# A change to a kernel

A Trainium2 kernel in raw Bass. Each change is traced through the code before it is run; then its result is given, and at the end why.

## The inputs

From the reference program:

~~~python
D_MODEL = 1024
BATCH = 1
SEQ = 256
DEPTH = 2
N_MIXERS = 2
PLE_DIM = 256
FFN_HIDDEN = ((8 * D_MODEL // 3 + 255) // 256) * 256
DA_HEADS = 8
DA_HEAD_DIM = D_MODEL // (2 * DA_HEADS)
Q_BLOCK = 128
NA_HEADS = 16
NA_HEAD_DIM = D_MODEL // NA_HEADS
GRID_W = 64
NA_KR = 8
NA_KC = 16
NORM_EPS = 1e-6
SUBLN_EPS = 1e-5
N_EVEN = (DEPTH + 1) // 2
N_ODD = DEPTH // 2
HEAD_DIM = 64
CONV_W = 3
A_W = D_MODEL // 2
B_W = D_MODEL - A_W
POOL_WINDOWS = (2, 4, 8, 16)
N_POOL = len(POOL_WINDOWS)
POOL_G = B_W // N_POOL
EV_IN_W = 3 * A_W + B_W
MIX_W = A_W + B_W
H_FOX = D_MODEL // (2 * HEAD_DIM)
H_MOBA = D_MODEL // (2 * HEAD_DIM)
H_ATT = H_FOX + H_MOBA
ATT_W = H_ATT * HEAD_DIM
OD_IN_W = 3 * ATT_W + H_FOX
ATTN_SCALE = HEAD_DIM ** -0.5
FOX_Q_BLOCK = 128
MOBA_BLOCK = 256
MOBA_TOPK = 3
MOBA_Q_CHUNK = 32
T5_BUCKETS = 32
T5_MAX_DIST = 128
FORGET_BIAS_INIT = 2.0
D_FF = 2816
RMS_EPS = 1e-6
_drawn_inputs = setup_inputs
def setup_inputs(seed=0):
    out = dict(first_inputs(seed))
    for name, value in second_inputs(seed + 1).items():
        if name != "x":
            out[name + "_2"] = value
    return out
def setup_inputs(seed=0):
    import zlib
    import numpy as np
    out = dict(_drawn_inputs(seed))
    spreads = {}
    factors = {'norm_ple': 5.121,
     'da_lambda_k1': 8.0,
     'da_lambda_q2': 8.0,
     'na_b_qkv': 3.552,
     'ffn_conv_b_2': 7.629}
    for name, (base, spread) in spreads.items():
        noise = np.random.default_rng([zlib.crc32(name.encode()), seed]).standard_normal(out[name].shape)
        drawn = base * np.exp(spread * noise) if base else spread * noise
        out[name] = jnp.asarray(drawn.astype(out[name].dtype))
    for name, factor in factors.items():
        out[name] = (out[name] * factor).astype(out[name].dtype)
    return out
~~~

## The kernel

This version passes the check below. Parts that the changes do not touch are left out, as marked.

~~~python
from contextlib import ExitStack
import numpy as np
import concourse.bass as bass
from concourse import mybir
F32 = mybir.dt.float32
F32R = mybir.dt.float32r
ALU = mybir.AluOpType
ACT = mybir.ActivationFunctionType
X = mybir.AxisListType.X
P = 128
D = 1024
S = 256
KT = D // P
TT = S // P
FFN = 2816
FT = FFN // P
HEADS = 16
PAIRS = HEADS // 2
DH = 64
# ... lines 20 to 23 left out
NEAR = 160
NEAR_AT = 96
RING = 3
# ... lines 27 to 30 left out
COL_CONV = (32, 32 + 3 * FT)
COL_CONVB = (32 + 6 * FT, 32 + 7 * FT)
COL_SUBLN = 32 + 8 * FT
# ... lines 34 to 38 left out
def make_plan():
    plan = []
    for layer in (0, 1):
        plan += [(f"v{layer}", "T", 4), (f"qk{layer}", "F", 8), (f"wo{layer}", "G", 4),
                 (f"ffn{layer}", "F", FT), (f"down{layer}", "D", 12),
                 (f"proj{layer}", "G", 1), (f"gate{layer}", "F", 4)]
    plan += [("ev", "F", 8), ("evout", "G", 4), ("ffn2", "F", FT), ("down2", "D", 12),
             ("v3", "T", 4), ("f3", "F", 1), ("qk3", "F", 8), ("wo3", "G", 4),
             ("ffn3", "F", FT), ("down3", "T", FT // 2)]
    start, at = {}, 0
    for name, kind, n in plan:
        start[name] = at
        at += n
    return plan, start, at
PLAN, START, NCHUNKS = make_plan()
# ... lines 54 to 58 left out
def width(c):
    for name, kind, n in PLAN:
        if START[name] <= c < START[name] + n:
            if name == "f3":
                return KT * F_W
            return 256 * D_TILES[(c - START[name]) % 3] if kind == "D" else CHUNK
FOURS = [name for name, _, _ in PLAN if name[:2] in ("wo", "v0", "v1", "v3") or name in ("evout", "down3")]
# ... lines 66 to 77 left out
UNITS = 2 * PAIRS
SC_BASE = (0, UNITS, 2 * UNITS)
TR_BASE = (0, PAIRS, PAIRS + UNITS)
PV_BASE = (0, PAIRS, 2 * PAIRS)
STEPS = 2 * (8 + 4)
MIX_BASE = {"wo0": 0, "wo1": 8, "evout": 16, "wo3": 19}
ATTENTIONS = (("qk0", "wo0", "v0"), ("qk1", "wo1", "v1"), ("qk3", "wo3", "v3"))
O_BUF, N_BUF = 0, 1
# ... lines 86 to 102 left out
def mixer_kernel(nc, w, cols, consts, evconst, out):
    with ExitStack() as ctx:
        def sb(name, shape, dt=F32, c=ctx):
            return c.enter_context(nc.sbuf_tensor(name, shape, dt))
# ... lines 107 to 113 left out
            xs = [sb(f"x{i}", [P, KT, 2, S], F32R, c) for i in range(2)]
        with ExitStack() as c:
            spare = [sb(f"spare{i}", [P, KT, 2, S], F32, c) for i in range(2)]
        ctx.enter_context(nc.sbuf_tensor("x_region", [P, 2 * KT * 2 * S], F32))
        with ExitStack() as c:
            nab = sb("nab", [P, HEADS, TT * NEAR], F32, c)
            nmask = sb("nmask", [P, TT * NEAR], F32, c)
        with ExitStack() as c:
            t5b = sb("t5b", [P, 8, 384], F32, c)
            fkey = sb("fkey", [P, 8, S], F32, c)
        with ExitStack() as c:
            dist = sb("dist", [P, TT * S], F32, c)
            onrm = sb("onrm", [P, TT, P], F32, c)
            osq = sb("osq", [P, TT, P], F32, c)
        ctx.enter_context(nc.sbuf_tensor("bias_region", [P, HEADS * 6 * GRID_W], F32))
        with ExitStack() as c:
            hid = sb("hid", [P, FT, 2, S], F32R, c)
            gu = sb("gu", [P, RING, 2, S], F32, c)
            acc = sb("acc", [P, RING, S], F32, c)
        with ExitStack() as c:
# ... lines 134 to 140 stand in the diff
        vbias = prob[:, 2:4, :].rearrange("p a b -> p (a b)")
        with ExitStack() as c:
            z = sb("z", [P, 12, S], F32, c)
            pool = sb("pool", [P, 3, 4, 16 + S], F32, c)
            cval = sb("cval", [P, 4, S], F32, c)
# ... lines 146 to 152 stand in the diff
        rst = sb("rst", [P, S])
        ones = sb("ones", [P, P])
        col = sb("col", [P, NCOLS])
        gcol = sb("gcol", [P, 88])
        gmid = sb("gmid", [P, KT])
        gsc = sb("gsc", [P, KT])
        cst = sb("cst", [P, NCONST])
        lamv = sb("lamv", [P, 4, DH])
        tiny = sb("tiny", [P, 16])
        nmax = sb("nmax", [P, UNITS, TT])
        sums = sb("sums", [P, UNITS, TT])
        rsum = sb("rsum", [P, UNITS, TT])
        ostat = sb("ostat", [P, 3, PAIRS, TT])
        half = sb("half", [P, 16])
        fquery = sb("fquery", [P, TT, 8])
        fsum = sb("fsum", [P, 8])
        ps = ctx.enter_context(nc.psum_tensor("ps", [P, 8, 512], F32))
        x0_in = [sem(f"x0_in{p}") for p in range(4)]
        w0_in = [sem(f"w0_in{a}") for a in range(4)]
        w1_in = [sem(f"w1_in{a}") for a in range(2)]
# ... lines 173 to 233 left out
        probT_ok = sem("probT_ok")
        pv_out = sem("pv_out")
# ... lines 236 to 239 left out
        mix_hi = sem("mix_hi")
        mix_lo = sem("mix_lo")
# ... lines 242 to 271 left out
        def bank(b):
            return ps[:, b, :]
# ... lines 274 to 291 left out
        def scaled_pair(p):
            return probT[:, p % 2, :].rearrange("p (k t) -> p k t", k=2)
# ... lines 294 to 296 left out
        def chunk_sources(name, i):
# ... lines 298 to 301 left out
            if KIND[name] == "D":
# ... lines 303 to 311 left out
                r = W[:, col0:col0 + 256].rearrange("(k p) n -> p k n", p=P)
                return [r[:, 0:4, :], r[:, 4:8, :]]
            row = 256 * (EVOUT_ORDER[i] if name in ("evout", "wo3") else i)
            r = W[row:row + 256, :].rearrange("(k p) n -> p k n", p=P)
            return [r[:, 0:1, :], r[:, 1:2, :]]
        def x_source(p):
            return w["x"][2 * p * P:(2 * p + 2) * P, :].rearrange("(k p) t -> p k t", p=P)
        def first_piece(t, q):
            if q < 4:
                return t[:, 0, 512 * q:512 * (q + 1)]
            return t[:, 1, D * (q - 4):D * (q - 3)]
        def chunk_slots(name, i):
            c = START[name] + i
            if KIND[name] in "TG":
                return [slot2(raw, c)[:, a:a + 1, :] for a in range(2)]
            s8 = slot8(raw, c, F_W if name == "f3" else 256)
            n = D_TILES[i % 3] if KIND[name] == "D" else KT
            return [s8[:, 0:n // 2, :], s8[:, n // 2:n, :]]
        EV_ORDER = (6, 7, 2, 3, 4, 5, 0, 1)
        EVOUT_ORDER = (2, 3, 0, 1)
        def qk_tile(name, i):
# ... lines 333 to 338 stand in the diff
            return (turn, jj - n) if jj >= n else (turn - 1, jj - n + RING)
        def ffn_chunks(engine, body):
            for jj in range(RING):
                body(0, jj)
            with engine.Fori(1, FT // RING) as turn:
                for jj in range(RING):
                    body(turn, jj)
            body(FT // RING, 0)
        gfin = spare[0][:, 0:2, :, :].rearrange("p a b t -> p (a b t)")
        def fsq(q):
            return spare[0][:, 4 + q, :, :].rearrange("p b t -> p (b t)")
        def hg_part(q):
            return spare[1][:, q, :, :].rearrange("p b t -> p (b t)")
        def y_part(q):
            return spare[1][:, 4 + q, :, :].rearrange("p b t -> p (b t)")
        def final_rstd(t):
            return fsum[:, 6 + t:7 + t]
        def gu_gate(i):
            return gu[:, i % RING, :, :].rearrange("p a b -> p (a b)")
        block = ctx.enter_context(nc.Block())
        @block.sync
        def _(sp):
# ... lines 361 to 368 left out
            for a in range(4):
                cs = slice((a % 2) * 512, (a % 2 + 1) * 512)
# ... lines 371 to 413 left out
        def _(gp):
# ... lines 415 to 423 left out
            nc.gpsimd.tensor_scalar(gsc[:], fin, D ** -0.5, None, ALU.mult).then_inc(gmid_ok, 1)
# ... lines 425 to 444 left out
            for layer in range(2):
                if layer == 0:
                    for j in range(PAIRS):
# ... lines 448 to 506 left out
        def _(ac):
# ... lines 508 to 512 left out
            def split(c, turn=0):
# ... lines 514 to 519 left out
                nc.scalar.copy(whi[:, c % RING, 0:n], raw[:, c % RING, 0:n]).then_inc(w_hi, 1)
            def split_first(q):
                ac.wait_ge(w0_in[q] if q < 4 else w1_in[q - 4], 16)
                nc.scalar.copy(first_piece(whi, q), first_piece(raw, q)
                               ).then_inc(w_hi if q in (3, 5) else first_hi, 1)
            def split_third():
                ac.wait_ge(w_in[2], 32)
                for kk in range(2):
                    nc.scalar.copy(slot2(whi, 2)[:, kk, :], slot2(raw, 2)[:, kk, :]
# ... lines 529 to 532 left out
            def split_p(layer):
                praw, phi, _ = p_parts(layer)
                ac.wait_ge(p_in, 16 * (layer + 1))
                nc.scalar.copy(phi, praw).then_inc(p_hi, 1)
# ... lines 537 to 542 left out
            def take_x(name, p):
                h_ready(name, p)
                if name == "mix1":
# ... lines 546 to 549 left out
                    nc.scalar.copy(xs[XBUF[name]][:, 2 * p:2 * p + 2, 0, :],
# ... lines 551 to 555 left out
            def squares(name, p):
# ... lines 557 to 564 left out
                nc.scalar.activation(square_tile(p), hpair(p), ACT.Square, scale=D ** -0.5
                                     ).then_inc(sq_ok, 1)
            def pair(name, p):
# ... lines 568 to 574 left out
            def scaled_hi(a, p0):
                for p in range(p0, p0 + 2):
                    ac.wait_ge(xn_ok, 4 * a + p + 1)
                    nc.scalar.copy(xs[N_BUF][:, 2 * p:2 * p + 2, 0, :], scaled_pair(p)
                                   ).then_inc(xn_hi, 1)
            def copy_out(name, i):
                c, at = START[name] + i, qk_tile(name, i)
                ac.wait_ge(w_used, c + 1)
                scale = 0.125 if i % 2 == 0 else 1.0
                if name == "qk0":
                    dst = qkT[:, at:at + 2, :].rearrange("p f t -> p (f t)")
# ... lines 586 to 589 left out
                if name == "qk3":
                    nc.scalar.activation(qkT[:, at:at + 2, :], ps[:, b0:b0 + 2, S:2 * S], ACT.Copy,
                                         scale=scale).then_inc(qk_half, 1)
                    return
                if i == 0:
                    ac.wait_ge(cst_ok, 1)
                for f in range(2):
                    ins = nc.scalar.activation(qkT[:, at + f, :], bank(b0 + f)[:, S:2 * S],
                                               ACT.Identity, bias=pcol(COL_BQK + at + f),
                                               scale=scale)
                ins.then_inc(qk_half, 1)
            def attention(a):
                base, units = SC_BASE[a], UNITS
                qk, wo, _ = ATTENTIONS[a]
                ob = xs[O_BUF]
                def exps(u):
                    ac.wait_ge(max_ok, base + u + 1)
                    for t in range(TT):
                        off, n = span(a, t)
                        ins = nc.scalar.activation(prob[:, u % 4, off:off + n],
                                                   prob[:, u % 4, off:off + n], ACT.Exp,
                                                   bias=nmax[:, u, t:t + 1],
                                                   accum_out=sums[:, u, t:t + 1])
                    ins.then_inc(exp_ok, 1)
# ... lines 614 to 623 stand in the diff
                        ins = nc.scalar.activation(osq[:, t, :], bank(7)[:, t * P:(t + 1) * P],
                                                   ACT.Square, accum_out=ostat[:, 0, j, t:t + 1])
                    ins.then_inc(o_sq, 1)
                def take_o(j):
                    if a == 0:
                        if j == 0:
                            ac.wait_ge(cst_ok, 1)
                        ac.wait_ge(o_tr, j + 1)
                        nc.scalar.activation(ob[:, j, 0, :], bank(7)[:, S:2 * S], ACT.Copy,
                                             scale=pcol(COL_SUBLN)).then_inc(mix_hi, 1)
                    else:
                        ac.wait_ge(pv_out, PV_BASE[a] + j + 1)
                        nc.scalar.copy(ob[:, pair_at(a, j), 0, :], bank(7)[:, 0:S]
                                       ).then_inc(mix_hi, 1)
                for s in range(STEPS):
                    j = (s - 4) // 2
                    if s % 2 == 0:
                        if a == 0 and s >= 8:
                            take_o(j - 2)
                        if a and 0 <= j - 1 < PAIRS:
                            take_T(2 * j - 1)
                        if 0 <= j < PAIRS:
                            exps(2 * j)
                        if a == 0 and 0 <= j - 1 < PAIRS:
# ... lines 648 to 656 stand in the diff
                            take_T(2 * j)
                        if s < 16:
                            copy_out(qk, s // 2)
                        if s < STEPS - 3:
                            split(START[qk] + s // 2 + RING)
                    if s == (STEPS - 2 if a else STEPS - 3):
                        split(last(wo) - 1 + RING)
            def ffn(layer):
                name = f"ffn{layer}"
                conv = layer >= 2
                c0, base = START[name], FT * layer
                def value(jj):
                    return acc[:, jj:jj + 1, :] if conv else gu[:, jj:jj + 1, 0, :]
                def hi(turn, jj):
                    j = RING * turn + jj
                    ac.wait_ge(mul_ok, base + 1 + j)
                    nc.scalar.copy(hid[:, bass.ds(j, 1), 0, :], value(jj)).then_inc(hid_hi, 1)
                def silu(turn, jj):
                    j = RING * turn + jj
                    if conv:
                        ac.wait_ge(conv_ok, FT * (layer - 2) + 1 + j)
                        at = acc[:, jj, :]
                    else:
                        ac.wait_ge(gu_ok, base + 1 + j)
                        at = gu[:, jj, 0, :]
                    nc.scalar.activation(at, at, ACT.Silu).then_inc(silu_ok, 1)
                def chunk(turn, jj):
# ... lines 684 to 686 left out
                    if conv:
# ... lines 688 to 690 left out
                        nc.scalar.copy(gu[:, jj, :, :], ps[:, b0:b0 + 2, S:2 * S]
# ... lines 692 to 708 left out
                    nc.scalar.copy(gu[:, jj, :, :], ps[:, b0:b0 + 2, S:2 * S]
# ... lines 710 to 715 left out
                if conv:
                    silu(FT // RING, 0)
                    hi(FT // RING - 1, RING - 1)
                hi(FT // RING, 0)
            def down(layer, name):
                for i in range(12):
                    if i % 3 == 2:
                        pair(name, i // 3)
                    split(START[f"down{layer}"] + i + RING)
            def final():
                for q in range(4):
# ... lines 727 to 730 left out
                    nc.scalar.activation(fsq(q), bank(q), ACT.Square, scale=D ** -0.5,
# ... lines 732 to 740 left out
            nc.scalar.copy(sums[:, 0, :], ones[:, 0:TT])
# ... lines 742 to 761 left out
            for layer in range(2):
                wo, gate = f"wo{layer}", f"gate{layer}"
# ... lines 764 to 777 left out
                for p in range(4):
                    pair(f"ffn{layer}", p)
                split(last(wo) + RING)
# ... lines 781 to 787 left out
                for i in range(4):
# ... lines 789 to 794 left out
                    if i < 3:
                        split(START[gate] + i + RING)
                        pair(target, i)
# ... lines 798 to 812 left out
            nc.scalar.copy(eb[:, 0:4, 0, :], ya[:]).then_inc(mix_hi, 1)
            splits("evout", 1)
            for p in range(4):
                pair("ffn2", p)
# ... lines 817 to 834 left out
            for p in range(4):
                pair("ffn3", p)
# ... lines 837 to 841 left out
        def _(ve):
# ... lines 843 to 855 left out
            def half_split(c, part):
                ve.wait_ge(w_hi, c + 1)
                n = width(c) // 2
                cs = slice(part * n, (part + 1) * n)
# ... lines 860 to 863 left out
            def split_first(q):
                if q < 2:
                    ve.wait_ge(piece_hi, q + 1)
                elif q in (3, 5):
# ... lines 868 to 890 left out
            def lo_x(name, p):
                n, x = NORM[name], xs[XBUF[name]]
                if name == "mix1":
                    pair = slice(2 * p, 2 * p + 2)
                    ve.wait_ge(x_hi, 8 * n + 2 * p + 2)
                    nc.vector.tensor_tensor(x[:, pair, 1, :], xg[:, pair, :],
                                            x[:, pair, 0, :].bitcast(F32), ALU.subtract
# ... lines 898 to 1025 left out
            def lambdas():
                ve.wait_ge(lam_in, 16)
                for i in range(2):
                    ins = nc.vector.tensor_tensor_reduce(
                        out=onrm[:, 0, i * DH:(i + 1) * DH], in0=lamv[:, 2 * i, :],
# ... lines 1031 to 1062 left out
            def attention(a):
                base, units = SC_BASE[a], UNITS
                qk, wo, _ = ATTENTIONS[a]
                ob = xs[O_BUF]
                def near(row):
                    return row.rearrange("p (t k) -> p t k", t=TT)[:, :, 0:NEAR]
                def bias_max(u):
# ... lines 1070 to 1073 left out
                    elif u >= 4:
# ... lines 1075 to 1082 left out
                    elif a == 1:
# ... lines 1084 to 1103 left out
                    if a < 2:
                        rows = near(pr) if a else pr.rearrange("p (t k) -> p t k", t=TT)
                        ins = nc.vector.tensor_reduce(nmax[:, u, :], rows, X, ALU.max, negate=True)
# ... lines 1107 to 1135 left out
                    else:
                        for t in range(TT):
                            off, n = span(a, t)
                            pr = prob[:, u % 4, off:off + n]
                            ins = nc.vector.tensor_scalar(pr, pr, rsum[:, u, t:t + 1], None,
                                                          ALU.mult)
                    ins.then_inc(prob_ok, 1)
                def norm_o(j):
                    ve.wait_ge(o_rstd, j + 1)
                    if j:
                        ve.wait_ge(o_tr, j)
                    for t in range(TT):
                        ins = nc.vector.tensor_scalar(onrm[:, t, :], bank(7)[:, t * P:(t + 1) * P],
                                                      ostat[:, 2, j, t:t + 1], None, ALU.mult)
                    ins.then_inc(o_norm, 1)
                def lo_out(j):
                    ve.wait_ge(mix_hi, MIX_BASE[wo] + j + 1)
                    if a == 0:
                        ins = nc.vector.scalar_tensor_tensor(
                            out=ob[:, j, 1, :], in0=bank(7)[:, S:2 * S], scalar=pcol(COL_SUBLN),
                            in1=ob[:, j, 0, :].bitcast(F32), op0=ALU.mult, op1=ALU.subtract)
                    else:
                        at = pair_at(a, j)
                        ins = nc.vector.tensor_tensor(ob[:, at, 1, :], bank(7)[:, 0:S],
                                                      ob[:, at, 0, :].bitcast(F32), ALU.subtract)
                    ins.then_inc(mix_lo, 1)
                if a == 1:
                    ve.wait_ge(v_ok, 4 * a + 4)
                    nc.vector.memset(prob[:, :, NEAR:S], 0.0)
                if a == 0:
                    ve.wait_ge(lam_exp, 1)
                    link(nc.vector.tensor_tensor(tiny[:, 5:6], tiny[:, 3:4], tiny[:, 2:3],
                                                 ALU.subtract))
                    link(nc.vector.tensor_scalar(tiny[:, 4:5], tiny[:, 5:6], -LAM_INIT, None,
                                                 ALU.add))
                def add_halves(i):
                    ve.wait_ge(qk_half, 8 * (a - 1) + i + 1)
                    at, b0 = qk_tile(qk, i), 2 * (i % 2)
                    dst = qkT[:, at:at + 2, :]
                    nc.vector.scalar_tensor_tensor(
                        out=dst, in0=ps[:, b0:b0 + 2, 0:S], scalar=0.125 if i % 2 == 0 else 1.0,
                        in1=dst, op0=ALU.mult, op1=ALU.add).then_inc(copied, 1)
                for s in range(STEPS):
                    j = (s - 4) // 2
                    if s % 2 == 0:
                        if 0 <= j < PAIRS:
                            bias_max(2 * j)
# ... lines 1183 to 1194 stand in the diff
                        add_halves(s // 2)
                        if s > 1:
                            half_split(START[qk] + s // 2 - 1 + RING, 1)
                    elif 3 <= s < STEPS - 1:
                        split(START[qk] + s // 2 - 1 + RING)
                    if a == 0 and 0 <= j < PAIRS:
                        normalise(2 * j)
                        normalise(2 * j + 1)
                    if a == 0 and 0 <= j - 1 < PAIRS:
                        norm_o(j - 1)
            def ffn(layer):
                name = f"ffn{layer}"
                conv = layer >= 2
                c0, base = START[name], FT * layer
                def value(jj):
                    return acc[:, jj:jj + 1, :] if conv else gu[:, jj:jj + 1, 0, :]
                def lo(turn, jj):
                    j = RING * turn + jj
                    ve.wait_ge(hid_hi, base + 1 + j)
                    nc.vector.tensor_tensor(hid[:, bass.ds(j, 1), 1, :], value(jj),
                                            hid[:, bass.ds(j, 1), 0, :].bitcast(F32), ALU.subtract
                                            ).then_inc(hid_lo, 1)
                def mul(turn, jj):
                    j = RING * turn + jj
                    ve.wait_ge(silu_ok, base + 1 + j)
                    at = acc[:, jj, :] if conv else gu[:, jj, 0, :]
                    nc.vector.tensor_tensor(at, at, gu[:, jj, 1, :], ALU.mult).then_inc(mul_ok, 1)
                def taps(turn, jj):
# ... lines 1223 to 1225 left out
                    a, n = acc[:, jj, :], FT * (layer - 2) + 1 + j
# ... lines 1227 to 1234 left out
                def chunk(turn, jj):
# ... lines 1236 to 1239 left out
                    n = FT * layer + 1 + j
# ... lines 1241 to 1267 left out
                if conv:
                    taps(FT // RING, 0)
                mul(FT // RING, 0)
                lo(FT // RING - 1, RING - 1)
                lo(FT // RING, 0)
# ... lines 1273 to 1307 left out
            for layer in range(2):
                wo, gate = f"wo{layer}", f"gate{layer}"
                values(layer)
                attention(layer)
                updates(wo, WO_BANKS[wo], f"ffn{layer}")
# ... lines 1313 to 1353 left out
            def pooling():
                link(nc.vector.memset(pool[:, :, :, 0:16], 0.0))
                at = 0
                for level in range(4):
                    n, to = 1 << level, 2 if at == 1 else 1
                    link(nc.vector.tensor_tensor(pool[:, to, level:4, 16:16 + S],
                                                 pool[:, at, level:4, 16:16 + S],
                                                 pool[:, at, level:4, 16 - n:16 - n + S], ALU.add))
                    at = to
# ... lines 1363 to 1379 left out
            def pool_lo(g0):
                ve.wait_ge(mix_hi, MIX_BASE["evout"] + 1 + g0 // 2)
# ... lines 1382 to 1386 left out
                ins.then_inc(mix_lo, 1)
# ... lines 1388 to 1422 left out
            ve.wait_ge(mix_hi, MIX_BASE["evout"] + 3)
            nc.vector.tensor_tensor(eb[:, 0:4, 1, :], ya[:], eb[:, 0:4, 0, :].bitcast(F32),
                                    ALU.subtract).then_inc(mix_lo, 1)
# ... lines 1426 to 1474 left out
        def _(pe):
            mm = nc.tensor.matmul
            def x_ready(name, k):
                pe.wait_ge(x_lo, 8 * NORM[name] + k + 1)
            def sum_squares(name):
                n = NORM[name]
                if n == MID:
                    pe.wait_ge(both_ok, 1)
                    for a, src in enumerate((ssum[:, 0, :], cval[:, 0, :])):
                        for t in range(TT):
                            ins = mm(bank(SS)[:, 2 * a + t:2 * a + t + 1], src[:, t * P:(t + 1) * P],
# ... lines 1486 to 1491 left out
                for t in range(TT):
                    ins = mm(bank(SS)[:, t:t + 1], ssum[:, int(name == "mix1"), t * P:(t + 1) * P],
# ... lines 1494 to 1496 left out
            def spread_r(name):
# ... lines 1498 to 1501 left out
                for s in range(spreads_of(n)):
                    at = 0 if s else S
                    for t in range(TT):
                        ins = nc.tensor.transpose(bank(SS)[:, at + t * P:at + (t + 1) * P],
                                                  sq[:, s, t * P:(t + 1) * P], ident)
                ins.then_inc(r_out, 1)
            def three(dst, hi, lo, x, start, stop):
                mm(dst, hi, x[:, 0, :], start=start, stop=False)
                mm(dst, hi, x[:, 1, :], start=False, stop=False)
                return mm(dst, lo, x[:, 0, :], start=False, stop=stop)
            def times_hi(dst, hi, x, start, stop):
                return mm(dst, hi, x.rearrange("p a t -> p (a t)"), start=start, stop=stop)
            def times_lo(dst, lo, x):
                return mm(dst[:, 0:S], lo, x[:, 0, :], start=False, stop=False)
            def f_both(b, c, x, ready):
                hi, lo = slot8(whi, c), slot8(wlo, c)
                pe.wait_ge(w_lo, c + 1)
                for k in range(KT):
                    ready(k)
                    for f in range(2):
                        cs = slice(f * P, (f + 1) * P)
# ... lines 1523 to 1525 left out
            def f_tile(b, c, f, x, between=None, turn=0):
                hi, lo = slot8(whi, c), slot8(wlo, c)
                pe.wait_ge(w_lo, c + 1 + RING * turn)
                dst, cs = bank(b)[:, f * S:(f + 1) * S], slice(f * P, (f + 1) * P)
# ... lines 1530 to 1536 left out
            def f_chunk(b, c, name, fresh=False, turn=0, middle=None):
# ... lines 1538 to 1546 left out
                for k in range(KT):
                    x_ready(name, k)
                    for f in range(2):
                        cs = slice(f * P, (f + 1) * P)
# ... lines 1551 to 1553 left out
            def f_pair(banks, c, name):
                x = xs[XBUF[name]]
                for k0, k1 in ((0, 4), (4, 6), (6, KT)):
                    for i in range(2):
                        hi, lo = slot8(whi, c + i), slot8(wlo, c + i)
                        pe.wait_ge(w_lo, c + i + 1)
                        for k in range(k0, k1):
                            x_ready(name, k)
                            for f in range(2):
                                cs = slice(f * P, (f + 1) * P)
# ... lines 1564 to 1568 left out
            def wide_both(banks, c, x, ready):
                hi, lo = slot8(whi, c), slot8(wlo, c)
                pe.wait_ge(w_lo, c + 1)
                def by_hi(k, f):
                    return mm(bank(banks[f]), hi[:, k, f * P:(f + 1) * P],
                              x[:, k, :, :].rearrange("p a t -> p (a t)"),
                              start=k == 0, stop=k == KT - 1)
                def by_lo(k, f):
                    return mm(bank(banks[f])[:, 0:S], lo[:, k, f * P:(f + 1) * P], x[:, k, 0, :],
# ... lines 1578 to 1584 left out
            def wide_tile(b, c, f, x, between):
                hi, lo = slot8(whi, c), slot8(wlo, c)
                pe.wait_ge(w_lo, c + 1)
                dst, cs = bank(b), slice(f * P, (f + 1) * P)
                def by_hi(k):
                    return mm(dst, hi[:, k, cs], x[:, k, :, :].rearrange("p a t -> p (a t)"),
                              start=k == 0, stop=k == KT - 1)
                def by_lo(k):
                    return mm(dst[:, 0:S], lo[:, k, cs], x[:, k, 0, :], start=False, stop=False)
# ... lines 1594 to 1602 left out
            def wide_chunk(banks, c, x, nk, fresh=None, turn=0, start=True, stop=True,
# ... lines 1604 to 1606 left out
                cols = [slice(f * P, (f + 1) * P) for f in range(2)]
# ... lines 1608 to 1634 left out
            def g_tile(banks, c, kk, d, x, start, stop):
                hi, lo = slot2(whi, c), slot2(wlo, c)
                ds = slice(d * P, (d + 1) * P)
# ... lines 1638 to 1650 left out
            def g_last(name, banks, x, ds, between=None):
                c = last(name)
                pe.wait_ge(w_lo, c + 1)
                for d in ds:
# ... lines 1655 to 1660 left out
                    elif d % 2 == 1:
                        ins.then_inc(part_out, 1)
            def g_row(name, banks, kk, x, between):
                c = last(name)
                pe.wait_ge(w_lo, c + 1)
                for d in range(KT):
# ... lines 1667 to 1671 left out
                    elif kk == 1 and d % 2 == 1:
                        ins.then_inc(part_out, 1)
            def first_chunk(x, hi, lo, v_banks):
                def product(part, weights, kk, n, start):
                    cs = slice(n * 512, (n + 1) * 512)
                    for t in range(TT):
                        ins = mm(bank(v_banks[2 * t + n]), x[:, kk, part, t * P:(t + 1) * P],
                                 weights[:, kk, cs], start=start, stop=False)
                    return ins
                for kk in range(2):
                    pe.wait_ge(x_hi, kk + 1)
                    for n in range(2):
                        if kk == 0:
                            pe.wait_ge(piece_hi, n + 1)
                        elif n == 0:
# ... lines 1687 to 1702 left out
            def t_op(name, xname):
# ... lines 1704 to 1707 left out
                for i in range(4):
# ... lines 1709 to 1712 left out
                    def piece(kk, t, n):
                        k = 2 * i + kk
                        ts, cs = slice(t * P, (t + 1) * P), slice(n * 512, (n + 1) * 512)
                        dst, end = bank(v_banks[2 * t + n]), k == KT - 1
                        mm(dst, x[:, k, 0, ts], hi[:, kk, cs], start=(k == 0), stop=False)
                        mm(dst, x[:, k, 0, ts], lo[:, kk, cs], start=False, stop=False)
                        return mm(dst, x[:, k, 1, ts], hi[:, kk, cs], start=False, stop=end)
# ... lines 1720 to 1750 left out
            def ffn(layer):
                name = f"ffn{layer}"
                c0 = START[name]
                def chunk(turn, jj):
                    first = isinstance(turn, int) and turn == 0
                    fresh = first and jj == 0
                    if not first:
                        pe.wait_ge(sum_ok, FT * layer + 1 + jj + RING * (turn - 1))
                    elif jj:
# ... lines 1760 to 1768 left out
            def down(layer, name):
                base = FT * layer
                for i in range(12):
# ... lines 1772 to 1774 left out
                    if part == 0 and g < 3:
                        pe.wait_ge(sum_ok, base + FT - 2 + g)
# ... lines 1777 to 1782 left out
            def down_t():
                n_chunks = COUNT["down3"]
                for i in range(n_chunks):
# ... lines 1786 to 1788 left out
                    pe.wait_ge(hid_lo, 3 * FT + 2 * i + 2)
                    def piece(kk, t, n):
                        f = 2 * i + kk
                        ts, cs = slice(t * P, (t + 1) * P), slice(n * 512, (n + 1) * 512)
                        dst, end = bank(2 * t + n), f == FT - 1
                        mm(dst, hid[:, f, 0, ts], hi[:, kk, cs], start=False, stop=False)
                        mm(dst, hid[:, f, 0, ts], lo[:, kk, cs], start=False, stop=False)
                        return mm(dst, hid[:, f, 1, ts], hi[:, kk, cs], start=False, stop=end)
# ... lines 1797 to 1808 left out
            def attention(a):
                base, units = SC_BASE[a], UNITS
                qk, wo, _ = ATTENTIONS[a]
                x, ob = xs[N_BUF], xs[O_BUF]
                def scores(j):
                    if j % 2 == 0:
                        pe.wait_ge(copied, COPY_BASE[qk] + j + 2)
                    if j:
                        pe.wait_ge(sc_free, base + 2 * j)
                    at = pair_at(a, j)
                    for t in range(TT):
                        off, n = span(a, t)
                        ts = slice(t * P, (t + 1) * P)
                        for m in range(2):
                            rows = slice(DH * m, DH * (m + 1))
                            k0 = NEAR_AT * t if a == 1 else 0
                            ins = mm(bank(4 + m)[:, off:off + n], qkT[rows, at, ts],
                                     qkT[rows, 8 + at, k0:k0 + n], start=True, stop=True)
                            if t == 1:
                                ins.then_inc(sc_out, 1)
                def transposes(u):
                    k = TR_BASE[a] + u
                    pe.wait_ge(prob_ok, k + 1)
                    if k >= 1:
                        pe.wait_ge(probT_ok, k)
                    src = prob[:, (2 * u if a == 0 else u) % 4, :]
                    for kt in range(TT):
                        for t in range(TT):
                            off, n = span(a, t)
                            if a == 1:
                                off = NEAR * t
                            elif kt * P >= n:
                                continue
                            ins = nc.tensor.transpose(bank(6)[:, tcol(a, kt, t):
                                                              tcol(a, kt, t) + P],
                                                      src[:, off + kt * P:off + (kt + 1) * P],
                                                      ident)
                    ins.then_inc(prob_tr, 1)
                def times_v(j):
                    b = bank(7)
                    if a == 0:
                        pe.wait_ge(probT_ok, j + 1)
                        if j:
                            pe.wait_ge(mix_lo, j)
                        pt = probT[:, j % 2, :]
                        for t in range(TT):
                            for kt in range(TT):
                                ins = mm(b[:, t * P:(t + 1) * P],
                                         pt[:, tcol(a, kt, t):tcol(a, kt, t) + P],
                                         v[:, kt, j * P:(j + 1) * P], start=(kt == 0),
                                         stop=(kt == TT - 1))
                    else:
                        pe.wait_ge(probT_ok, TR_BASE[a] + 2 * j + 2)
                        if j:
                            pe.wait_ge(mix_lo, MIX_BASE[wo] + j)
                        for kt in range(TT):
                            if a == 1:
                                q0, at = NEAR_AT * kt, S * kt
                                q1 = q0 + NEAR
                            else:
                                q0, q1 = P * kt, S
# ... lines 1870 to 1876 stand in the diff
                                         skip_group_check=a == 1)
                    ins.then_inc(pv_out, 1)
                def o_transposes(j):
                    pe.wait_ge(o_norm, j + 1)
                    for t in range(TT):
                        ins = nc.tensor.transpose(bank(7)[:, S + t * P:S + (t + 1) * P],
                                                  onrm[:, t, :], ident)
# ... lines 1884 to 1903 stand in the diff
                    j = (s - 4) // 2
                    between = lambda: halfway(s)
                    if s == 2 and a:
                        pe.wait_ge(v_ok, 4 * a + 2)
                    if s == 4:
                        pe.wait_ge(v_ok, 4 * (a + 1))
                        if a == 0:
                            pe.wait_ge(const_in, 32)
                    if a == 0 and s % 2 == 0 and 0 <= j < PAIRS and j % 2:
                        scores(j)
                    if s < 16:
                        i = s // 2
                        if a:
                            if s % 2 == 0 and i >= 2:
                                pe.wait_ge(copied, COPY_BASE[qk] + i - 1)
                            if a == 1 and s == 0:
                                wide_both((0, 1), START[qk], x,
                                          lambda k: pe.wait_ge(xn_lo, 4 * a + k // 2 + 1))
                            elif a == 2 or s > 1:
                                wide_tile(2 * (i % 2) + s % 2, START[qk] + i, s % 2, x, between)
                            continue
# ... lines 1925 to 1929 left out
                        elif s > 1:
                            f_tile(QK_BANKS[i % 3], START[qk] + i, s % 2, x, between)
                    else:
# ... lines 1933 to 1935 left out
                        pe.wait_ge(mix_lo, MIX_BASE[wo] + min(2 * i + kk + 1 + (a > 0 and i == 3), 8))
                        at = pair_at(a, 2 * i)
                        if i == 3 and a == 0:
                            g_row(wo, WO_BANKS[wo], kk, ob[:, at + kk, :, :], between)
                        elif i < 3:
                            g_piece(wo, WO_BANKS[wo], i, kk, ob[:, at + kk, :, :], between,
                                    last_copy if s == 16 else None)
                        else:
                            g_last(wo, WO_BANKS[wo], [ob[:, at, :, :], ob[:, at + 1, :, :]],
                                   range(4 * kk, 4 * kk + 4), between)
                    if s % 2 == 0 and 0 <= j - 1 < PAIRS:
# ... lines 1947 to 1949 left out
            for _ in range(14):
                mm(bank(0)[:, 0:P], ones[:], ones[:], start=True, stop=True)
# ... lines 1952 to 1975 left out
            for i in range(2, COUNT["ev"]):
# ... lines 1977 to 1984 left out
                if i == 5:
                    pe.wait_ge(copied, COPY_BASE["ev"] + 4)
                    pe.wait_ge(ev_in, 32)
                    for g in range(4):
                        pe.wait_ge(pool_ok, min(g, 1) + 1)
                        mm(bank(EVOUT_BANKS[g])[:, 0:S], pw[:, g, :],
# ... lines 1991 to 1993 left out
            for i in range(3):
                pe.wait_ge(mix_lo, MIX_BASE["evout"] + (2, 2, 3)[i])
# ... lines 1996 to 2012 left out
            pe.wait_ge(sum_ok, 4 * FT - 1)
            for k in range(KT):
                for t in range(TT):
                    mm(bank(2 * t + k // 4)[:, (k % 4) * P:(k % 4 + 1) * P],
# ... lines 2017 to 2023 left out
def tcol(a, kt, t):
    if a == 1:
        return NEAR * kt + t * P
    return kt * S + t * P if a < 2 or kt == 0 else S
# ... lines 2028 to 2035 left out
    return (np.broadcast_to(a, (P, TT, NEAR)) for a in places)
def constants():
# ... lines 2038 to 2050 left out
    inv = np.broadcast_to(inv[None], (P, 4, S)).copy()
# ... lines 2052 to 2062 left out
def kernel(**inputs):
# ... lines 2064 to 2078 left out
    w_f = np.zeros((D, F_W), np.float32)
    w_f[:, 0:8] = i["od_w_in_2"][0, :, 3072:]
    arrays = {
# ... lines 2082 to 2089 left out
        "lam": np.stack([i[f"da_lambda_{n}"][0] for n in ("q1", "k1", "q2", "k2")]),
# ... lines 2091 to 2107 left out
    out = nc.dram_tensor("out", (S, D), F32, kind="ExternalOutput").ap()
    for layer, (qkv, wo) in enumerate((("da_w_qkv", "da_w_o"), ("na_w_qkv", "na_w_o"))):
        w[f"qk{layer}"], w[f"v{layer}"] = w[qkv], w[qkv][:, 2048:3072]
        w[f"wo{layer}"] = w[wo]
# ... lines 2112 to 2123 left out
    return r.results[0]["out"].reshape(1, S, D)
~~~

## The check

Each version is built for the chip and then run in the instruction-level simulator with its race detector on. The run must end, and the outputs must be finite and agree with the reference within bounds. A version can fail by a data race, a semaphore race, a deadlock, NaN or inf, wrong values, a read of memory that it has not written, or a refusal by the build. The simulator fills memory that was never written with NaN and refuses most reads of bytes that still belong to an earlier tile.

## Change 1, to the kernel above

~~~diff
--- before.py
+++ after.py
@@ -134,7 +134,7 @@
             qkT = sb("qkT", [P, 16, S], F32, c)
             v = sb("v", [P, TT, D], F32, c)
             prob = sb("prob", [P, 4, TT * S], F32, c)
-            probT = sb("probT", [P, 2, TT * S], F32, c)
+            probT = sb("probT", [P, 4, TT * S], F32, c)
             fbias = sb("fbias", [P, 8, 384], F32, c)
             frow = sb("frow", [8, S], F32, c)
         xg = qkT[:, 8:16, :]
@@ -146,7 +146,7 @@
             ya = sb("ya", [P, 4, S], F32, c)
             pw = sb("pw", [P, 4, P], F32, c)
             icnt = sb("icnt", [P, 4, S], F32, c)
-        region = max(2 * FT * S + 3 * RING * S, 16 * S + TT * D + 6 * TT * S + 8 * 384 + S)
+        region = max(2 * FT * S + 3 * RING * S, 16 * S + TT * D + 8 * TT * S + 8 * 384 + S)
         ctx.enter_context(nc.sbuf_tensor("mix_region", [P, region], F32))
         sq = sb("sq", [P, 2, 2 * S])
         ssum = sb("ssum", [P, 2, 2 * S])
@@ -333,6 +333,10 @@
             return 8 * (i % 2) + (2 * (i // 2) + (4 if name == "qk3" else 0)) % PAIRS
         def pair_at(a, j):
             return (j + 4) % PAIRS if a == 2 else j
+        def pair_out(s):
+            if s >= STEPS - 4:
+                return s - (STEPS - 4) + PAIRS - 2 if s < STEPS - 2 else None
+            return (s - 9) // 2 if s % 2 and s >= 9 else None
         def earlier(turn, jj, n):
             if isinstance(turn, int) and RING * turn + jj < n:
                 return None
@@ -614,10 +618,13 @@
                 def take_T(u):
                     k = TR_BASE[a] + u
                     ac.wait_ge(prob_tr, k + 1)
-                    if k >= 2:
-                        ac.wait_ge(pv_out, k - 1 if a == 0 else PV_BASE[a] + u // 2)
+                    if a:
+                        ac.wait_ge(pv_out, PV_BASE[a] + max(u // 2 - 1, 0))
+                    elif k >= 2:
+                        ac.wait_ge(pv_out, k - 1)
                     n = (512, S + NEAR, 384)[a]
-                    nc.scalar.copy(probT[:, k % 2, 0:n], bank(6)[:, 0:n]).then_inc(probT_ok, 1)
+                    nc.scalar.copy(probT[:, k % (4 if a else 2), 0:n], bank(6)[:, 0:n]
+                                   ).then_inc(probT_ok, 1)
                 def square_o(j):
                     ac.wait_ge(pv_out, j + 1)
                     for t in range(TT):
@@ -648,9 +655,11 @@
                             take_T(j - 1)
                         if 0 <= j < PAIRS:
                             exps(2 * j + 1)
+                        if a and pair_out(s) is not None:
+                            take_o(pair_out(s))
                     else:
-                        if a and 0 <= j - 1 < PAIRS:
-                            take_o(j - 1)
+                        if a and pair_out(s) is not None:
+                            take_o(pair_out(s))
                         if a == 0 and 0 <= j - 1 < PAIRS:
                             square_o(j - 1)
                         if a and 0 <= j < PAIRS:
@@ -1183,12 +1192,14 @@
                             bias_max(2 * j + 1)
                         if a == 0 and s >= 8:
                             lo_out(j - 2)
+                        if a and pair_out(s) is not None:
+                            lo_out(pair_out(s))
                         continue
                     if a and 0 <= j < PAIRS:
                         normalise(2 * j)
                         normalise(2 * j + 1)
-                    if a and 0 <= j - 1 < PAIRS:
-                        lo_out(j - 1)
+                    if a and pair_out(s) is not None:
+                        lo_out(pair_out(s))
                     if a and s < 16:
                         if s > 1:
                             half_split(START[qk] + s // 2 - 1 + RING, 0)
@@ -1870,7 +1881,7 @@
                                 at = tcol(a, kt, kt)
                             for m in range(2):
                                 u = 2 * pair_at(a, j) + m
-                                rows, pt = slice(DH * m, DH * (m + 1)), probT[:, m, :]
+                                rows, pt = slice(DH * m, DH * (m + 1)), probT[:, (2 * j + m) % 4, :]
                                 ins = mm(b[rows, q0:q1], v[:, kt, u * DH:(u + 1) * DH],
                                          pt[:, at:at + q1 - q0],
                                          start=(kt == 0), stop=(kt == TT - 1),
@@ -1884,20 +1895,24 @@
                     ins.then_inc(o_tr, 1)
                 def halfway(s):
                     j = (s - 4) // 2
-                    if s % 2 == 0 and 0 <= j < PAIRS and (a or j % 2 == 0):
+                    if a:
+                        if s % 2 == 0 and 0 <= j - 2 < PAIRS - 1:
+                            times_v(j - 2)
+                        if s % 2 == 0 and 0 <= j < PAIRS:
+                            scores(j)
+                        if s % 2 == 0 and 0 <= j - 1 < PAIRS:
+                            transposes(2 * j - 1)
+                        if s % 2 == 1 and j == PAIRS:
+                            times_v(PAIRS - 1)
+                        if s % 2 == 1 and 0 <= j < PAIRS:
+                            transposes(2 * j)
+                        return
+                    if s % 2 == 0 and 0 <= j < PAIRS and j % 2 == 0:
                         scores(j)
-                    if a == 0:
-                        if s % 2 == 0 and s >= 8:
-                            o_transposes(j - 2)
-                        if s % 2 == 1 and 0 <= j - 1 < PAIRS:
-                            times_v(j - 1)
-                    elif s % 2 == 1 and 0 <= j <= PAIRS:
-                        if j:
-                            times_v(j - 1)
-                        if j < PAIRS:
-                            transposes(2 * j)
-                    elif s % 2 == 0 and 0 <= j - 1 < PAIRS:
-                        transposes(2 * j - 1)
+                    if s % 2 == 0 and s >= 8:
+                        o_transposes(j - 2)
+                    if s % 2 == 1 and 0 <= j - 1 < PAIRS:
+                        times_v(j - 1)
                 def last_copy():
                     pe.wait_ge(copied, COPY_BASE[qk] + 8)
                 for s in range(STEPS):
~~~

### Trace

1. Hunks in order.
- `probT` goes from 2 to 4 rows of `TT * S`; `region` term goes from 6 to 8 times `TT * S`.
- `pair_out(s)` is new: it maps a step to the pair drained from bank 7.
- `take_T` (Scalar): new `pv_out` wait for a>0, probT slot `k % 4`.
- Scalar step loop: `take_o(pair_out(s))` in even and odd steps.
- Vector step loop: `lo_out(pair_out(s))` likewise.
- `times_v` (Tensor) reads `probT[:, (2 * j + m) % 4, :]`.
- `halfway(s)`: for a>0, times_v moves to even steps for pair j-2, and to s odd with j == PAIRS for pair 7.

2. Space. Terms: 2·22·256+3·3·256 = 11264+2304 = 13568 floats for the FFN. The attention side is 4096+2048+8·512+3072+256 = 13568. The members are qkT 4096, v 2048, prob 4·512=2048, probT 2048, fbias 3072, frow 256: sum 13568. The old sum was 12544, below 13568, so the region does not grow. fbias and frow move up by 1024 floats, ending exactly at 13568. The z set holds 3072+3·4·272=3264+1024+1024+512+1024 plus unseen members, in its own context and unmoved.

3. Does moving fbias and frow create a new alias in time? They now occupy floats 10240 to 13568. hid spans 0 to 11264, gu 11264 to 12800, acc 12800 to 13568. Before, fbias was 9216 to 12288 and frow 12288 to 12544. frow now sits at 13312 to 13568, inside acc[2]; before it sat in gu. acc is used by ffn layer 2 and 3 (conv). fbias/frow writes are for attention a=2, after ffn2. Their writers are in left-out lines. frow needs gu and acc of ffn2 done. The last use of acc[2] is at chunk j=20 of 22, whose hid copy (`hi`) and `lo` precede those of j=21. An f3/v3 product depends on down2, which waits for `sum_ok` and hid_lo of all chunks, so anything derived from it follows. The new probT rows at 9216 to 10240 are inside hid (j=18,19), read by down; probT writes come after v and qk products of the next norm.

4. vbias is `prob[:, 2:4, :]`, unmoved. `xg = qkT[:, 8:16]` is unmoved. Does anything else use `probT`? `scaled_pair(p)` uses `p % 2`, rows 0 and 1, at the same place: norm stage. At the start of attention a=1 and a=2, the scaled pairs are read by `scaled_hi` and its lo on Vector, before the xn_lo waits that Tensor makes. Scalar writes probT[0] at the first take_T of step 5, after copy_outs that depend on all xn_lo. Closed for slots 0 and 1.

5. TR_BASE = (0, 8, 24). k = 8+u for a=1, 24+u for a=2; both bases are multiples of 4, so `k % 4` = u % 4. times_v reads (2j+m) % 4, where u=2j+m. They match.

6. Tensor order for a>0 from `halfway`, where j=(s-4)//2:
- s=4: scores(0). s=5: transposes(0).
- s=6: scores(1), transposes(1). s=7: transposes(2).
- s=8 (j=2): times_v(0), scores(2), transposes(3). s=9: transposes(4).
- s=10: times_v(1), scores(3), transposes(5).
- s=18 (j=7): times_v(5), scores(7), transposes(13). s=19: transposes(14).
- s=20 (j=8): times_v(6), transposes(15). `j - 2 < 7` holds for 6.
- s=21 (j=8): times_v(7).
- s=22 (j=9): `0 <= 7 < 7` is false.
All eight pairs run once.

7. pair_out with STEPS=24: s=9→0, 11→1, 13→2, 15→3, 17→4, 19→5, then s=20→6, s=21→7, s=22 and 23→None. Every pair comes once. On Scalar, take_o(0) at s=9 waits `pv_out` base+1, from times_v(0) at Tensor s=8.

8. Scalar order for a>0. Even s: take_T(2j-1) for 0<=j-1<8, exps(2j), exps(2j+1), take_o. Odd s: take_o, then `take_T(2 * j)` when j<8, then copy_out and split.
- s=5: take_T(0). s=6: take_T(1), exps(2,3). s=7: take_T(2). s=8: take_T(3), exps(4,5). s=9: take_o(0), take_T(4). s=10: take_T(5).
- s=20 (j=8): take_T(15), take_o(6). s=21: take_o(7).
Waits: take_T(u) needs pv_out base + max(u//2-1,0). take_T(4): base+1, times_v(0) done, so slot 0 is free. take_T(5): base+1, slot 1 also pair 0. take_T(6): base+2. take_T(15): base+6; its slot 3 was u=11, pair 5, and times_v(5) gives base+6. Matches exactly.

9. First trips: take_T(0..3) wait base+0, all of the previous attention's times_v. Slots 2 and 3 have no earlier reader in attention 1; hid readers (down0) finished long before, as qk1 input depends on them.

10. Deadlock around mix_lo. times_v(j) waits `mix_lo` MIX_BASE+j. times_v(1) at Tensor s=10 needs lo_out(0), at Vector s=9. Vector s=9 order: normalise(4), normalise(5), lo_out(0), add_halves. lo_out(0) needs mix_hi from take_o(0) at Scalar s=9, needing times_v(0) at s=8, needing probT_ok base+2 from take_T(1) at Scalar s=6. normalise(4) needs exps(4) at Scalar s=8, after take_T(3), which needs transposes(3) at Tensor s=8, which needs prob_ok 4 from Vector s=7. Clear.

11. Tail. Tensor s=20: times_v(6) waits mix_lo base+6, lo_out(5) at Vector s=19, take_o(5) at Scalar s=19, times_v(5) at Tensor s=18. Then transposes(15) waits probT_ok TR_BASE+15, take_T(14) at Scalar s=19; fine. Scalar s=20: take_T(15) waits that transpose and pv_out base+6 (done), take_o(6) waits times_v(6), done. Vector s=20: lo_out(6). Tensor s=21: times_v(7) waits probT_ok for u=15 (Scalar s=20) and mix_lo base+7 (Vector s=20). Scalar and Vector s=21 drain it.

12. Output projection on Tensor. For s>=16 the piece waits mix_lo `min(2i+kk+1+(a>0 and i==3), 8)`; i and kk are set in left-out lines. s runs 16 to 23 with eight (i,kk) steps, so i=(s-16)//2 and kk=s%2. Then s=16 waits 1, s=17: 2, s=18: 3, s=19: 4, s=20: 5, s=21: 6, s=22: 8, s=23: 8. Is the wait met before the needed halfway call?
- s=20: needs 5, lo_out(4) at s=17. fine.
- s=21: needs 6, lo_out(5) at s=19; times_v(5) at Tensor s=18. fine.
- s=22: needs 8; times_v(7) ran in s=21's halfway. fine.

13. Does `halfway` run at s=21? It is passed as `between` to g_piece with i=2, kk=1. The old code also relied on it at s=21 (j=8, times_v(7)). For s=20 too. Inside g_last at s=22 nothing is needed.

14. Bank 7 hazards. times_v(j) overwrites 0:S of bank 7 after mix_lo j, which follows both readers, Scalar and Vector. For j=0, a=1, there is no mix_lo wait. The prior users of bank 7 are the previous attention and possibly norms (SS) or projections; old order put times_v(0) later than transposes(1) at s=7, now s=8, so later only. probT_ok waits remain. WO_BANKS are left out; during s=16 to 23 bank 7 was already live in the same span to s=21.

15. Bank 6. transposes(u) waits probT_ok k, order u=0,1,2.. preserved: at s=8 transposes(3), s=9 transposes(4). Fine.

16. prob slots: normalised `u % 4` is overwritten by bias_max(u+4), whose waits under `elif u >= 4` are in left-out lines. For u=4 at Vector s=8, transposes(0) at Tensor s=5 must be done, and for u=5 transposes(1) at s=6. For u=7 at Vector s=10: transposes(3), Tensor s=8, unchanged step. If the wait is on prob_tr, the order holds. Could it be on pv_out? The Trainium skill does not say; the printed transposes are what read prob, so prob_tr is natural.

17. scores order: was scores(j) first in even halfway, now after times_v(j-2). At s=8: times_v(0) waits probT_ok u=1 (Scalar s=6) only. bias_max(4) at Vector s=8 waits sc_out after scores(2). times_v(1) at s=10 waits mix_lo 1, Vector s=9, which precedes bias_max(6) of s=10. times_v(6) at s=20 has no scores beside it. No cycle. Does Scalar s=9 take_o(0) wait behind anything? exps(4,5) at s=8 need max_ok from Vector s=8, needing scores(2) at Tensor s=8, after times_v(0), satisfied.

18. copied and add_halves: Vector s=9 lo_out(0) then add_halves(4) waits qk_half from copy_out(4) at Scalar s=9, after take_T(4), which waits transposes(4) at Tensor s=9's halfway; that waits prob_ok 5, from normalise(4) at Vector s=9 before lo_out. And copy_out(4) waits w_used for chunk 4, finished at Tensor s=9. Fine.

19. Quadrant races in times_v: m=0 and m=1 write rows 0:64 and 64:128 of bank 7 from different probT slots, all on Tensor. Accumulation: start at kt=0 per column range and rows, unchanged. The operands remain [P, n] slices at an even row stride.

20. Does a stale probT wait break a=1 to a=2? take_T(0) for a=2 waits pv_out 16, all of attention 1. A check of the old counterpart gives PV_BASE + 0, the same. z and pool (at 0 upward) overlap probT between: evout operands at about float 9216 to 9920 are finished before qk3.

21. Weighing. The riskiest new access is take_T(u) overwriting slot u%4 while times_v(u//2-2) may read it; `PV_BASE[a] + max(u // 2 - 1, 0)` closes it exactly. The leftover risks are frow and fbias landing on acc, and prob reuse waits in left-out lines. No printed line leads to a failure, so a pass is forecast.

Verdict before the run: it passes the check (chance of passing: 84 in 100).

### Result

The version passed the check. It also gave the right result on a Trainium2 chip.

## Why change 1 passed

A near version failed with a data race:

~~~text
PsumBankConflict: PSUM bank conflict (core 0): PE WRITE(ps) and the earlier Activation READ(ps) both use PSUM bank 7, partitions 0-31, and nothing orders them: the earlier instruction is Activation instruction #310 and engine PE is only synchronized with Activation instructions through #307.
Prior Instruction I-1355 : ACT TensorCopy wait:S[pv_out]>=9 out=[dt.float32r@x0_set:[[4096, 128], [1, 256]]] in=[dt.float32@ps_set+3584:[[4096, 128], [1, 256]]]  update:S[mix_hi]++1
[cut]
~~~

From that version to this one:

~~~diff
--- before.py
+++ after.py
@@ -334,10 +334,8 @@
         def pair_at(a, j):
             return (j + 4) % PAIRS if a == 2 else j
-        def pv_half(j):
-            return bank(7)[:, S * (j % 2):S * (j % 2 + 1)]
-        def with_values(j):
-            if j == PAIRS:
-                return (PAIRS - 2, PAIRS - 1)
-            return (j - 2,) if 0 <= j - 2 < PAIRS - 2 else ()
+        def pair_out(s):
+            if s >= STEPS - 4:
+                return s - (STEPS - 4) + PAIRS - 2 if s < STEPS - 2 else None
+            return (s - 9) // 2 if s % 2 and s >= 9 else None
         def earlier(turn, jj, n):
             if isinstance(turn, int) and RING * turn + jj < n:
@@ -643,5 +641,5 @@
                     else:
                         ac.wait_ge(pv_out, PV_BASE[a] + j + 1)
-                        nc.scalar.copy(ob[:, pair_at(a, j), 0, :], pv_half(j)
+                        nc.scalar.copy(ob[:, pair_at(a, j), 0, :], bank(7)[:, 0:S]
                                        ).then_inc(mix_hi, 1)
                 for s in range(STEPS):
@@ -658,8 +656,9 @@
                         if 0 <= j < PAIRS:
                             exps(2 * j + 1)
+                        if a and pair_out(s) is not None:
+                            take_o(pair_out(s))
                     else:
-                        if a:
-                            for pair in with_values(j):
-                                take_o(pair)
+                        if a and pair_out(s) is not None:
+                            take_o(pair_out(s))
                         if a == 0 and 0 <= j - 1 < PAIRS:
                             square_o(j - 1)
@@ -1167,5 +1166,5 @@
                     else:
                         at = pair_at(a, j)
-                        ins = nc.vector.tensor_tensor(ob[:, at, 1, :], pv_half(j),
+                        ins = nc.vector.tensor_tensor(ob[:, at, 1, :], bank(7)[:, 0:S],
                                                       ob[:, at, 0, :].bitcast(F32), ALU.subtract)
                     ins.then_inc(mix_lo, 1)
@@ -1194,11 +1193,12 @@
                         if a == 0 and s >= 8:
                             lo_out(j - 2)
+                        if a and pair_out(s) is not None:
+                            lo_out(pair_out(s))
                         continue
                     if a and 0 <= j < PAIRS:
                         normalise(2 * j)
                         normalise(2 * j + 1)
-                    if a:
-                        for pair in with_values(j):
-                            lo_out(pair)
+                    if a and pair_out(s) is not None:
+                        lo_out(pair_out(s))
                     if a and s < 16:
                         if s > 1:
@@ -1871,6 +1871,6 @@
                     else:
                         pe.wait_ge(probT_ok, TR_BASE[a] + 2 * j + 2)
-                        if j >= 2:
-                            pe.wait_ge(mix_lo, MIX_BASE[wo] + j - 1)
+                        if j:
+                            pe.wait_ge(mix_lo, MIX_BASE[wo] + j)
                         for kt in range(TT):
                             if a == 1:
@@ -1883,5 +1883,5 @@
                                 u = 2 * pair_at(a, j) + m
                                 rows, pt = slice(DH * m, DH * (m + 1)), probT[:, (2 * j + m) % 4, :]
-                                ins = mm(pv_half(j)[rows, q0:q1], v[:, kt, u * DH:(u + 1) * DH],
+                                ins = mm(b[rows, q0:q1], v[:, kt, u * DH:(u + 1) * DH],
                                          pt[:, at:at + q1 - q0],
                                          start=(kt == 0), stop=(kt == TT - 1),
~~~

Moving `times_v` from one pair behind to two pairs behind touches two reuses: the probT slots and bank 7.

Bank 7 is the delicate one. For `j` from 1 on, `times_v(j)` overwrites `bank(7)[:, 0:S]` only after `pe.wait_ge(mix_lo, MIX_BASE[wo] + j)`. That count needs `lo_out(j - 1)`, which itself waits for `take_o(j - 1)` through `mix_hi`, so both readers have finished. `pair_out` drains each pair in a step before that of the next pair's `times_v` (one per odd step from s=9 to s=19, then s=20 pair 6 and s=21 pair 7), so the stricter wait is met and causes no cycle.

The near version split bank 7 into halves and waited only `if j >= 2`, for `j - 1`. The message names Activation's read with `pv_out>=9`, which is `take_o(0)` of attention 1 (8 + 0 + 1), at `ps_set+3584`, bank 7's first 256 columns. The PE write is not named; likely it is `times_v(1)` writing the other half with no mix_lo wait. The rule comes from the message and the Trainium skill's PSUM page: two engines conflict by bank and 32-partition quadrant, so disjoint columns do not separate them. The page adds a hardware error on the chip; no chip run of the near version is shown.

probT slots are held by `PV_BASE[a] + max(u // 2 - 1, 0)`: u=15 waits base+6, when pair 5, the last reader of slot 3, is done.

The trace in hindsight. The forecast was right. Step 14 decided it for bank 7 ("which follows both readers"), steps 8 and 9 for probT, steps 10 to 12 for the absence of a cycle. Step 21 ranked the probT slot as riskiest, while the near version broke on bank 7.

Step 2 is false: "plus unseen members". The diff prints the rest of that set, so it is 3072+3264+1024+1024+512+1024 = 9920 floats. Step 20 misnames the overlap: `z` and `pool` end at float 6336, below probT at 8192. The members that overlap probT are the end of `ya`, `pw` and `icnt`, and floats 9216 to 9920, under the new rows, belong to `icnt` alone.

Step 3 (writers of fbias and frow), step 13 (the body of `g_piece`), step 14 (WO_BANKS) and step 16 (the wait under `elif u >= 4`, guessed as prob_tr) rested on left-out lines. The pass settles them for the simulator; the right result on the chip speaks for the chip.

To carry over. When a change delays or splits the use of a PSUM accumulator, check that each Tensor write waits for every other engine's read of the same bank and quadrant, even in other columns, and that the drain schedule can meet that wait.
